# A change to a kernel

A Trainium2 kernel in raw Bass. Each change is traced through the code before it is run; then its result is given, and at the end why.

## The inputs

From the reference program:

~~~python
D_MODEL = 1024
BATCH = 1
SEQ = 1024
DEPTH = 1
DEC_BATCH = 1
DEC_SEQ = 512
PAST_LEN = 128
D_MIX = D_MODEL
D_RWKV = D_MIX // 2
RWKV_HEAD = 64
RWKV_HEADS = D_RWKV // RWKV_HEAD
D_HGRN = D_MIX - D_RWKV
HGRN_HEAD = 128
HGRN_HEADS = D_HGRN // HGRN_HEAD
DECAY_LORA = 64
AAA_LORA = 64
GATE_LORA = 128
HGRN_CHUNK = 32
N_GROUPS = 4
EXPERTS_PER_GROUP = 8
N_EXPERTS = N_GROUPS * EXPERTS_PER_GROUP
TOP_K_IN_GROUP = 2
D_EXPERT = 512
MOE_BLOCK = 128
NORM_EPS = 1e-6
HGRN_NORM_EPS = 1e-5
LNX_EPS = RWKV_HEAD * 1e-5
C_R = 0
C_K = C_R + D_RWKV
C_V = C_K + D_RWKV
C_WD = C_V + D_RWKV
C_AD = C_WD + 2 * DECAY_LORA
C_GD = C_AD + 2 * AAA_LORA
C_RWKV_END = C_GD + GATE_LORA
C_Q = C_RWKV_END
C_F = C_Q + D_HGRN
C_I = C_F + 2 * D_HGRN
C_G = C_I + D_HGRN
D_IN = C_G + D_HGRN
kernel_name = "hymba_rwkv7_hgrn2_hmoe_encoder"
~~~

The reference program's inputs, by name, type and shape:

~~~text
x_prompt: float32 [1, 1024, 1024]
x_sample: float32 [1, 512, 1024]
norm1_w: float32 [1, 1024]
w_in: float32 [1, 1024, 4480]
mu_shift: float32 [1, 1920]
rwkv_w0: float32 [1, 2, 512]
rwkv_w2: float32 [1, 2, 64, 512]
rwkv_a0: float32 [1, 2, 512]
rwkv_a2: float32 [1, 2, 64, 512]
rwkv_g2: float32 [1, 128, 512]
rwkv_k_k: float32 [1, 512]
rwkv_k_a: float32 [1, 512]
rwkv_r_k: float32 [1, 8, 64]
rwkv_lnx_w: float32 [1, 512]
rwkv_lnx_b: float32 [1, 512]
hgrn_lb: float32 [2, 2, 512]
hgrn_gnorm_w: float32 [1, 128]
w_out: float32 [1, 1024, 1024]
norm2_w: float32 [1, 1024]
router_group_w: float32 [1, 1024, 4]
router_group_b: float32 [1, 4]
router_expert_w: float32 [1, 1024, 32]
router_expert_b: float32 [1, 32]
moe_w_gate: float32 [1, 32, 1024, 512]
moe_w_up: float32 [1, 32, 1024, 512]
moe_w_down: float32 [1, 32, 512, 1024]
final_norm_w: float32 [1024]
~~~

## The kernel

This version passes the check below. Parts that the changes do not touch are left out, as marked.

~~~python
from contextlib import ExitStack
import numpy as np
import concourse.bass as bass
from concourse import mybir
F32 = mybir.dt.float32
I32 = mybir.dt.int32
U32 = mybir.dt.uint32
ALU = mybir.AluOpType
ACT = mybir.ActivationFunctionType
AX_X = mybir.AxisListType.X
P = 128
D = 1024
KT = D // P
SEQ_P, SEQ_S = 1024, 512
T = SEQ_P + SEQ_S
SPAN = 512
SPANS = T // SPAN
TILES = T // P
# ... lines 19 to 21 left out
RH = 64
PAIRS = DR // P
# ... lines 24 to 29 left out
NG, EG, NE, DE = 4, 8, 32, 512
KD = DE // P
NBLK = 2 * T // P + NE - 1
NBLK += NBLK % 2
NSLOT = NBLK + 3
SEGMENTS = ((0, SEQ_P // P), (SEQ_P // P, SEQ_S // P))
SPANS_P = SEQ_P // SPAN
def slot(d, s):
    return s if d == 0 or s >= SPANS_P else SPANS_P - 1 - s
def step_of(c):
    last = SEQ_P // CH - 1
    return last - c if c <= last else last + CHUNKS - c
WAY = (slice(None), slice(None, None, -1))
class Marks:
    def __init__(self, sem, names, base=0):
        self.sem, self.names, self.base, self.k = sem, names.split(), base, 0
    def inc(self, name):
        assert self.names[self.k] == name, (self.names[self.k], name)
        self.k = (self.k + 1) % len(self.names)
        return self.sem, 1
    def ago(self, name, step, back):
        return None if isinstance(step, int) and step < back else self.at(name, step - back)
    def at(self, name, step):
        return self.sem, step * len(self.names) + (self.base + self.names.index(name) + 1)
class Kernel:
    def __init__(self, nc, args, outs, upto):
        self.nc, self.a, self.outs, self.upto = nc, args, outs, upto
        self.ctx = ExitStack()
    def sem(self, name):
        return self.ctx.enter_context(self.nc.semaphore(name))
    def dram(self, name, shape, dt=F32):
        return self.nc.dram_tensor(name, shape, dt, kind="Internal").ap()
    def build(self):
        nc = self.nc
        with self.ctx:
            self.keep = self.ctx
            sb = lambda n, s, dt=F32: self.ctx.enter_context(nc.sbuf_tensor(n, s, dt))
# ... lines 67 to 74 stand in the diff
            self.kq = self.dram("kq", (2, PAIRS, 2, P, T))
            self.vtok = self.dram("vtok", (2, T, DR))
            self.itok = self.dram("itok", (2, T, DR))
            self.bonusv = self.dram("bonusv", (PAIRS, P, T))
            self.rgate = self.dram("rgate", (PAIRS, P, T))
            self.hgate = self.dram("hgate", (PAIRS, P, T))
            self.rdecay = self.dram("rdecay", (2, PAIRS, P, CHUNKS))
            self.hdecay = self.dram("hdecay", (2, PAIRS, P, CHUNKS))
            self.yT = self.dram("yT", (2, 2 * PAIRS, P, T))
            self.x1 = self.dram("x1", (T, D))
            self.h2 = self.dram("h2", (T, D))
            self.slots = self.dram("slots", (NSLOT * P, 2), U32)
            self.ytok = self.dram("ytok", (2 * T + P, D))
# ... lines 88 to 98 left out
            self.logits = sb("logits", [P, TILES, NG + NE])
# ... lines 100 to 104 left out
            with ExitStack() as ectx:
                wsb = lambda n, s: ectx.enter_context(nc.sbuf_tensor("e_" + n, s, F32))
                self.wg, self.wu = ([wsb(f"{n}{u}", [P, KT, DE]) for u in range(2)] for n in ("wg", "wu"))
                self.wd = [wsb(f"wd{u}", [P, KD, D]) for u in range(2)]
                self.wg_loaded, self.wu_loaded, self.wd_loaded = ([self.sem(f"e_{n}_loaded{u}") for u in range(2)]
                                                                  for n in ("wg", "wu", "wd"))
                if self.upto >= 7:
                    self.route()
                if self.upto >= 8:
                    self.experts()
            if self.upto >= 9:
                self.combine()
    def waits(self, eng, *waits):
        for w in waits:
            if w is not None:
# ... lines 120 to 129 stand in the diff
        eng.dma_start(dst[0, t0:t0 + SPAN, cols].rearrange("(i p) n -> p i n", p=P), tiles).then_inc(sem, 16)
        by_step = dst[1, :, cols].rearrange("(c k) n -> k c n", k=CH)
        for q in range(P // CH):
            first = step_of(s * CW + q)
            rows = by_step[:, first - (CW - P // CH):first + 1:P // CH][:, ::-1]
            eng.dma_start(rows, tiles[q * CH:(q + 1) * CH]).then_inc(sem, 16)
    def constants(self):
        nc = self.nc
        made = self.sem("const_made")
        with nc.Block() as block:
            @block.gpsimd
            def _(pool):
                nc.gpsimd.memset(self.ident[:], 0.0).then_inc(made, 1)
                nc.gpsimd.memset(self.headsum[:], 1.0).then_inc(made, 1)
                nc.gpsimd.memset(self.allsum[:], 1.0).then_inc(made, 1)
                pool.wait_ge(made, 3)
                nc.gpsimd.affine_select(out=self.ident[:], in_=self.ident[:], compare_op=ALU.not_equal, fill=1.0,
                                        base=0, pattern=[[-1, P]], channel_multiplier=1).then_inc(made, 1)
                nc.gpsimd.affine_select(out=self.headsum[:, 0:RH], in_=self.headsum[:, 0:RH], compare_op=ALU.is_gt,
                                        fill=0.0, base=RH, pattern=[[0, RH]], channel_multiplier=-1).then_inc(made, 1)
                nc.gpsimd.affine_select(out=self.headsum[:, RH:], in_=self.headsum[:, RH:], compare_op=ALU.is_ge,
                                        fill=0.0, base=-RH, pattern=[[0, RH]], channel_multiplier=1).then_inc(made, 1)
                pool.wait_ge(made, 6)
    def norm_in(self):
        nc = self.nc
        with ExitStack() as ctx:
# ... lines 156 to 159 left out
            ss = sb("n_ss", [P, 2])
            rt = sb("n_rt", [P, 2])
# ... lines 162 to 164 left out
            x_loaded = [self.sem(f"n_x_loaded{u}") for u in range(2)]
            w_loaded = self.sem("n_w_loaded")
            act = Marks(self.sem("n_act_done"), "squares root")
            dve = Marks(self.sem("n_dve_done"), "meansq inverse scaled turned")
            pe = Marks(self.sem("n_pe_done"), "transposed")
            eps = 1e-6
# ... lines 171 to 175 left out
            with nc.Block() as block:
                @block.sync
                def _(sp):
                    sp.sem_inc(dve.sem, 2 * 4)
                    with nc.allow_non_contiguous_dma(reason="a small weight, channel-major"):
                        sp.dma_start(w[:], self.a["norm1_w"][0].rearrange("(c p) -> p c", p=P)).then_inc(w_loaded, 16)
                    def load(src, k, t, u, turn):
                        self.hold_sp(sp, dve.at("scaled", t))
                        sp.dma_start(x[:, u], src[bass.ds(k * P, P), :]).then_inc(x_loaded[u], 16)
                    tiles(sp, load)
                @block.scalar
                def _(eng):
                    def squares(src, k, t, u, turn):
                        eng.wait_ge(x_loaded[u], turn * 16 + 16)
                        eng.wait_ge(*dve.at("meansq", t))
                        nc.scalar.activation(junk[:, u], x[:, u], ACT.Square,
                                             accum_out=ss[:, u:u + 1]).then_inc(*act.inc("squares"))
                        eng.wait_ge(*dve.at("meansq", t + 2))
                        nc.scalar.activation(rt[:, u:u + 1], rs[:, u:u + 1], ACT.Sqrt).then_inc(*act.inc("root"))
                    tiles(eng, squares)
                @block.vector
                def _(eng):
# ... lines 198 to 214 left out
                def _(eng):
                    def transposes(src, k, t, u, turn):
                        self.hold_pe(eng, dve.at("scaled", t + 2), dve.at("turned", t))
                        for c in range(KT):
                            last = nc.tensor.transpose(pt[u][:, c * P:(c + 1) * P], xs[:, u, c * P:(c + 1) * P],
                                                       self.ident[:])
                        last.then_inc(*pe.inc("transposed"))
                    tiles(eng, transposes)
    def project_rwkv(self):
# ... lines 224 to 226 left out
        at = [s * SPAN if s < SEQ_P // SPAN else s * SPAN + 2 for s in range(SPANS)]
        W = T + 2
        with ExitStack() as ctx:
            sb = lambda n, s, dt=F32: ctx.enter_context(nc.sbuf_tensor(n, s, dt))
            psum = lambda n: ctx.enter_context(nc.psum_tensor(n, [P, SPAN], F32))
# ... lines 232 to 240 left out
            sg, av, gi, gx, kd, bv = ([sb(f"r_{n}_{d}", [P, SPAN]) for d in range(2)]
# ... lines 242 to 255 left out
            params = self.sem("r_params")
# ... lines 257 to 277 left out
            with nc.Block() as block:
                @block.sync
                def _(sp):
# ... lines 281 to 356 left out
                    def norm(j):
                        for s in range(SPANS):
                            waits = [act_norm.at(f"sq{s}", j)]
                            if s:
                                waits.append(dve_norm.at(f"max{s - 1}", j))
                            self.hold_pe(eng, *waits)
                            nc.tensor.matmul(pn[:], self.headsum[:], ksq[:], start=True, stop=True
                                             ).then_inc(*pe_norm.inc(f"ss{s}"))
# ... lines 365 to 599 left out
                        nc.vector.tensor_tensor(bst[:], pg[:], mv, ALU.mult).then_inc(*dve_aux.inc("bonus"))
# ... lines 601 to 616 left out
    def mix_rwkv_project_hgrn(self):
        nc = self.nc
        a_in = self.a
        G = 2 * PAIRS
# ... lines 621 to 1083 left out
                    def join(m):
                        u = m % 2
                        self.waits(eng, dve_s.at("clamp2", m))
                        nc.vector.tensor_tensor(head[u][:, 1:], head[u][:, 1:], tail[u][:, :-1], ALU.add
                                                ).then_inc(*dve_s.inc("join"))
# ... lines 1089 to 1149 left out
    def mix_hgrn(self):
        nc = self.nc
        G = 2 * PAIRS
        NC = P // CH
        with ExitStack() as ctx:
# ... lines 1155 to 1189 left out
            with nc.Block() as block:
                @block.gpsimd
                def _(pool):
                    nc.gpsimd.memset(mask[:], 1.0).then_inc(filled, 1)
                    pool.wait_ge(filled, 1)
                    for q in range(NC):
                        r = slice(q * CH, (q + 1) * CH)
                        for d, sign in ((0, 1), (1, -1)):
                            m = mask[r, d, r]
                            nc.gpsimd.affine_select(out=m, in_=m, compare_op=ALU.is_ge, fill=0.0,
                                                    base=0, pattern=[[sign, CH]], channel_multiplier=-sign
# ... lines 1201 to 1204 left out
                def _(sp):
                    sp.dma_start(decay[:], self.hdecay.rearrange("d j p c -> p (d j) c")).then_inc(decay_loaded, 16)
                    def load(c):
# ... lines 1208 to 1228 left out
                def _(eng):
# ... lines 1230 to 1281 left out
                def _(eng):
# ... lines 1283 to 1292 left out
                def _(eng):
# ... lines 1294 to 1304 left out
                    nc.vector.tensor_tensor(to2[:, :, :, 0:1], step(1), step(2), ALU.mult).then_inc(spread, 1)
                    eng.wait_ge(spread, 4)
                    nc.vector.tensor_tensor(upto[:, :, :, 1:2], upto[:, :, :, 0:1], step(1), ALU.mult).then_inc(spread, 1)
                    nc.vector.tensor_copy(to3[:, :, :, 2:3], step(3)).then_inc(spread, 1)
                    nc.vector.tensor_tensor(to3[:, :, :, 1:2], step(2), step(3), ALU.mult).then_inc(spread, 1)
                    nc.vector.tensor_tensor(to3[:, :, :, 0:1], to2[:, :, :, 0:1], step(3), ALU.mult).then_inc(spread, 1)
                    eng.wait_ge(spread, 8)
                    nc.vector.tensor_tensor(upto[:, :, :, 2:3], upto[:, :, :, 1:2], step(2), ALU.mult).then_inc(spread, 1)
                    eng.wait_ge(spread, 9)
                    nc.vector.tensor_tensor(upto[:, :, :, 3:4], upto[:, :, :, 2:3], step(3), ALU.mult).then_inc(spread, 1)
                    eng.wait_ge(spread, 10)
                    by_chunk = lambda ap: ap.rearrange("p g (n t) -> p g n t", t=CH)
                    def scaled(c):
                        u = c % 2
                        self.waits(eng, (kq_loaded[u], (c // 2 + 1) * 32), pe_f.ago("T", c, 2))
# ... lines 1320 to 1329 left out
                        self.waits(eng, pe_o.ago("o", c, 3))
# ... lines 1331 to 1333 left out
                    def masked(c):
                        u = c % 2
                        self.waits(eng, pe_f.at("S", c), pe_o.ago("o", c, 2))
# ... lines 1337 to 1340 left out
                    def state(c):
                        self.waits(eng, pe_kv.at("kv", c), dve_y.ago("y", c, 1), pe_o.ago("o", c, 1))
# ... lines 1343 to 1345 left out
                        last.then_inc(*dve_y.inc("y"))
                    scaled(0)
                    masked(0)
                    scaled(1)
                    for c in range(TILES):
                        if c + 1 < TILES:
                            masked(c + 1)
                        state(c)
                        if c + 2 < TILES:
                            scaled(c + 2)
    def mixer_out(self):
        nc = self.nc
        a = self.a
# ... lines 1359 to 1592 stand in the diff
                                                ).then_inc(*dve_t.inc("meansq"))
                        self.waits(eng, act_t.at("root", t))
                        nc.vector.reciprocal(rq[:, u:u + 1], rq[:, u:u + 1]).then_inc(*dve_t.inc("inv"))
# ... lines 1596 to 1604 stand in the diff
        NJ = (XB - 1) // P
        with ExitStack() as ctx:
            sb = lambda n, s, dt=F32: ctx.enter_context(nc.sbuf_tensor("q_" + n, s, dt))
            count_i = sb("count_i", [P, NE], I32)
            count, below = sb("count", [P, NE]), sb("below", [P, NE])
            limit = sb("limit", [P, NJ])
            token = [sb(f"token{k}", [P, TILES, 2], U32) for k in range(2)]
            unused = sb("unused", [P, NSLOT, 2], U32)
            block_i, blocks_f = sb("block_i", [P, NBLK], I32), sb("blocks_f", [P, NBLK])
            ended = sb("ended", [P, NBLK, NE])
# ... lines 1615 to 1618 left out
            gmax, gmin, gsum, pg, inv, m1, m2, diff, e2, lowest = (
# ... lines 1620 to 1626 left out
            before = sb("before", [P, TILES + 1, NE])
            over = sb("over", [P, NE, NJ])
            dest = [sb(f"dest{k}", [P, TILES], U32) for k in range(2)]
            nb, end, base = (sb(n, [P, NE]) for n in ("nb", "end", "base"))
# ... lines 1631 to 1642 left out
            pe = Marks(self.sem("q_pe"), "rank tot")
# ... lines 1644 to 1649 left out
            wide = lambda ap, n: ap.unsqueeze(2).broadcast_to((P, TILES, n))
            each_tile = lambda ap, n: ap.unsqueeze(1).broadcast_to((P, TILES, n))
            with nc.Block() as block:
                @block.sync
                def _(sp):
                    self.load_gate_up(sp, 0, 0)
                    self.load_down(sp, 0, 0)
                    self.waits(sp, pool.at("unused", 0))
                    with nc.allow_non_contiguous_dma(reason="pairs of indices"):
                        sp.dma_start(self.slots.rearrange("(b p) o -> p b o", p=P), unused[:]).then_inc(cleared, 16)
                @block.gpsimd
                def _(eng):
# ... lines 1662 to 1671 left out
                    nc.gpsimd.affine_select(out=strict[:], in_=strict[:], compare_op=ALU.is_gt, fill=0.0, base=0,
                                            pattern=[[1, P]], channel_multiplier=-1).then_inc(*pool.inc("strict"))
# ... lines 1674 to 1681 left out
                def _(eng):
                    self.waits(eng, dve.at("gd", 0))
                    nc.scalar.activation(ge[:], gd[:], ACT.Exp).then_inc(*act.inc("ge"))
                    self.waits(eng, dve.at("diff", 0))
                    nc.scalar.activation(e2[:], diff[:], ACT.Exp).then_inc(*act.inc("e2"))
                @block.tensor
                def _(eng):
                    self.waits(eng, dve.at("picked", 0), pool.at("strict", 0))
                    flat = picked[:].rearrange("p t e -> p (t e)")
                    nc.tensor.matmul(ps_rank[:], strict[:], flat, start=True, stop=True).then_inc(*pe.inc("rank"))
                    nc.tensor.matmul(ps_tot[:], self.allsum[:], flat, start=True, stop=True).then_inc(*pe.inc("tot"))
                @block.vector
                def _(eng):
# ... lines 1695 to 1745 left out
                    v.tensor_scalar(inv[:], e2[:], 1.0, None, ALU.add).then_inc(*dve.inc("add"))
# ... lines 1747 to 1779 left out
                    v.tensor_scalar(base[:], base[:], float(P), None, ALU.mult).then_inc(*dve.inc("base"))
# ... lines 1781 to 1800 left out
                    v.tensor_scalar(expert_f[:], expert_f[:], float(NE - 1), None, ALU.min).then_inc(*dve.inc("last"))
# ... lines 1802 to 1810 left out
        for dst, name, loaded in ((self.wg, "moe_w_gate", self.wg_loaded), (self.wu, "moe_w_up", self.wu_loaded)):
# ... lines 1812 to 1814 left out
        src = self.a["moe_w_down"][0].rearrange("e (c p) n -> p (e c) n", p=P)[:, bass.ds(e * KD, KD)]
# ... lines 1816 to 1822 left out
            slots = sb("slots", [P, NSLOT, 2], U32)
# ... lines 1824 to 1897 left out
                    def turn(b, u, half):
                        self.hold_pe(eng, (x_loaded[u], half * 16 + 16),
                                     None if isinstance(b, int) else act_x.at("turned", b - 1),
                                     None if isinstance(b, int) else dve_x.at("turned", b - 1))
                        for c in range(KT):
                            last = nc.tensor.transpose(ps_t[:, c * P:(c + 1) * P], x[u][:, c:D:KT], self.ident[:])
                        last.then_inc(*pe_x.inc("turned"))
# ... lines 1905 to 1928 left out
                    def turn(b, u):
                        self.waits(eng, pe_x.at("turned", b), pe.at("up", b - 2))
                        nc.scalar.activation(xT[u][:, 0:512], ps_t[:, 0:512], ACT.Copy).then_inc(*act_x.inc("turned"))
# ... lines 1932 to 1942 left out
                    def turn(b, u):
                        self.waits(eng, pe_x.at("turned", b), pe.at("up", b - 2))
                        nc.vector.tensor_copy(xT[u][:, 512:], ps_t[:, 512:]).then_inc(*dve_x.inc("turned"))
# ... lines 1946 to 1953 left out
    def combine(self):
        nc = self.nc
        EPS = 1e-6
        with ExitStack() as ctx:
            sb = lambda n, s, dt=F32: ctx.enter_context(nc.sbuf_tensor("c_" + n, s, dt))
            AHEAD = 4
# ... lines 1960 to 1963 left out
            ss, rq = sb("ss", [P, TILES]), sb("rq", [P, TILES])
# ... lines 1965 to 1973 left out
                    def load(t):
                        u = t % AHEAD
                        self.waits(sp, dve.ago("out", t, AHEAD))
                        sp.dma_start(x1[u][:], self.x1[t * P:(t + 1) * P]).then_inc(x_loaded[u], 16)
                        for k in range(2):
                            sp.dma_start(y[k][u][:], self.ytok[k * T + t * P:k * T + (t + 1) * P]
                                         ).then_inc(x_loaded[u], 16)
# ... lines 1981 to 2042 left out
~~~

## The check

Each version is built for the chip and then run in the instruction-level simulator with its race detector on. The run must end, and the outputs must be finite and agree with the reference within bounds. A version can fail by a data race, a semaphore race, a deadlock, NaN or inf, wrong values, a read of memory that it has not written, or a refusal by the build. The simulator fills memory that was never written with NaN and refuses most reads of bytes that still belong to an earlier tile.

## Change 1, to the kernel above

~~~diff
--- before.py
+++ after.py
@@ -67,8 +67,6 @@
             self.ident = sb("ident", [P, P])
             self.headsum = sb("headsum", [P, P])
             self.allsum = sb("allsum", [P, P])
-            self.sp_turn = self.sem("sp_turn")
-            self.pe_turn = self.sem("pe_turn")
             self.pool_turn = self.sem("pool_turn")
             self.kb = self.dram("kb", (2, PAIRS, P, CHUNKS, 2 * CH))
             self.ar = self.dram("ar", (2, PAIRS, P, CHUNKS, 2 * CH))
@@ -120,10 +118,8 @@
                 eng.wait_ge(*w)
     def hold_sp(self, sp, *waits):
         self.waits(sp, *waits)
-        sp.sem_inc(self.sp_turn, 1)
     def hold_pe(self, pe, *waits):
         self.waits(pe, *waits)
-        pe.sem_inc(self.pe_turn, 1)
     def store_tokens(self, eng, dst, src, s, cols, sem):
         t0 = s * SPAN
         tiles = src[:].rearrange("p (i n) -> p i n", n=P)
@@ -1359,234 +1355,280 @@
         EPS_R, EPS_H, EPS_2 = RH * 1e-5, 1e-5, 1e-6
         KY = 2 * PAIRS
         ITEMS = KY * SPANS
+        GT = SPAN // P
+        RING_B, RING_G = 3, 2
         with ExitStack() as ctx:
             sb = lambda n, s, dt=F32: ctx.enter_context(nc.sbuf_tensor(n, s, dt))
+            psum = lambda n, s: ctx.enter_context(nc.psum_tensor("o_ps_" + n, s, F32))
             y = sb("o_y", [P, KY, T])
-            of, ob, bv, gt, sq, rt = ([sb(f"o_{n}{u}", [P, SPAN]) for u in range(2)]
-                                      for n in ("of", "ob", "bv", "gt", "sq", "rt"))
+            ob = [sb(f"o_ob{u}", [P, SPAN]) for u in range(RING_B)]
+            bv, gt = ([sb(f"o_{n}{u}", [P, SPAN]) for u in range(RING_G)] for n in ("bv", "gt"))
+            sq, inv = ([sb(f"o_{n}{u}", [P, SPAN]) for u in range(2)] for n in ("sq", "inv"))
+            gather = sb("o_gather", [P, KY, P])
+            spread = sb("o_spread", [P, KY, P])
+            eps = sb("o_eps", [P, 1])
             wout = sb("o_wout", [P, KY, D])
             wr = sb("o_wr", [P, KT, NG + NE])
             lnw, lnb, gn = sb("o_lnw", [P, PAIRS]), sb("o_lnb", [P, PAIRS]), sb("o_gn", [P, 1])
             n2w = sb("o_n2w", [P, D])
             rbias = sb("o_rbias", [P, NG + NE])
             x, x1, h2, h2T, junk = ([sb(f"o_{n}{u}", [P, D]) for u in range(2)] for n in ("x", "x1", "h2", "h2T", "j"))
-            ss, rq, rr = (sb("o_" + n, [P, 2]) for n in ("ss", "rq", "rr"))
-            ps_mean = ctx.enter_context(nc.psum_tensor("o_ps_mean", [P, SPAN], F32))
-            ps_ss = ctx.enter_context(nc.psum_tensor("o_ps_ss", [P, SPAN], F32))
-            ps_out = ctx.enter_context(nc.psum_tensor("o_ps_out", [P, D], F32))
-            ps_t = ctx.enter_context(nc.psum_tensor("o_ps_t", [P, D], F32))
-            ps_r = ctx.enter_context(nc.psum_tensor("o_ps_r", [P, NG + NE], F32))
+            ss, rq = (sb("o_" + n, [P, 2]) for n in ("ss", "rq"))
+            ps_mean, ps_ss, ps_wide = psum("mean", [P, SPAN]), psum("ss", [P, SPAN]), psum("wide", [P, SPAN])
+            ps_out = psum("out", [P, D])
+            ps_t = psum("t", [P, D])
+            ps_r = psum("r", [P, NG + NE])
             params = self.sem("o_params")
+            filled = self.sem("o_filled")
             wout_loaded = self.sem("o_wout_loaded")
-            loaded = [self.sem(f"o_loaded{u}") for u in range(2)]
+            y_loaded = [self.sem(f"o_y_loaded{u}") for u in range(RING_B)]
+            g_loaded = [self.sem(f"o_g_loaded{u}") for u in range(RING_G)]
             x_loaded = [self.sem(f"o_x_loaded{u}") for u in range(2)]
             x1_stored = [self.sem(f"o_x1_stored{u}") for u in range(2)]
             h2_stored = [self.sem(f"o_h2_stored{u}") for u in range(2)]
-            pe_r = Marks(self.sem("o_pe_r"), "mean")
-            pe_n = Marks(self.sem("o_pe_n"), "ss")
-            act_n = Marks(self.sem("o_act_n"), "sq root")
-            dve_a = Marks(self.sem("o_dve_a"), "sum centre")
-            dve_n = Marks(self.sem("o_dve_n"), "var inv norm scaled bonus gated")
+            pe_y = Marks(self.sem("o_pe_y"), "mean0 mean1 ss0 mean2 ss1 mean3 ss2 " + " ".join(
+                [f"ss{i}" for i in range(3, KY)] + [f"wide{i}" for i in range(KY)]))
+            act_y = Marks(self.sem("o_act_y"), " ".join([f"sq{i}" for i in range(KY)] + ["root"]))
+            dve_y = Marks(self.sem("o_dve_y"), "sum0 sum1 sum2 centre0 sum3 centre1 sum4 centre2 sum5 centre3 sum6 sum7 "
+                          "var inv " + " ".join(f"norm{i} shift{i} gated{i}" if i < PAIRS else f"norm{i} gated{i}"
+                                                for i in range(KY)))
             pe_t = Marks(self.sem("o_pe_t"), "out")
             pe_h = Marks(self.sem("o_pe_h"), "turned routed")
             act_t = Marks(self.sem("o_act_t"), "sq root")
             act_h = Marks(self.sem("o_act_h"), "turned")
             dve_t = Marks(self.sem("o_dve_t"), "x1 meansq inv h2")
-            dve_h = Marks(self.sem("o_dve_h"), "logits")
+            dve_l = Marks(self.sem("o_dve_logits"), "logits")
+            FILLED = 9
             is_r = lambda n: n % KY < PAIRS
-            rank = lambda n: n // KY * PAIRS + n % KY
-            loads = [4 if is_r(n) else 3 for n in range(ITEMS)]
-            loads_by = [sum(loads[n % 2:n + 1:2]) * 16 for n in range(ITEMS)]
+            of = lambda marks, name, n: marks.at(f"{name}{n % KY}", n // KY) if n >= 0 else None
+            span = lambda n: slice(n // KY * SPAN, (n // KY + 1) * SPAN)
             src = lambda t: a["x_prompt"][0, t * P:(t + 1) * P] if t * P < SEQ_P else \
                 a["x_sample"][0, t * P - SEQ_P:(t + 1) * P - SEQ_P]
-            def schedule(item, tile):
+            def g_by(n):
+                return 16 * sum(2 if is_r(m) else 1 for m in range(n % RING_G, n + 1, RING_G))
+            def schedule(measure, solve, finish, half0, half1, routed):
                 for s in range(SPANS + 1):
-                    for i in range(KY):
-                        if s < SPANS:
-                            item(KY * s + i)
-                        if s and i % 2:
-                            tile((s - 1) * (SPAN // P) + i // 2)
-                tile(TILES)
+                    pieces = [(p, GT * (s - 1) + j) for j in range(GT) for p in (half0, half1, routed)] if s else []
+                    if s == SPANS:
+                        slots = []
+                    else:
+                        slots = [(measure, KY * s + i) for i in range(KY)] + [(solve, s)] + \
+                                [(finish, KY * s + i) for i in range(KY)]
+                    done = 0
+                    for k, (f, n) in enumerate(slots):
+                        f(n)
+                        while done < len(pieces) * (k + 1) // len(slots):
+                            pieces[done][0](pieces[done][1])
+                            done += 1
+                    for p, t in pieces[done:]:
+                        p(t)
+                half0(TILES)
+                routed(TILES)
             with nc.Block() as block:
+                @block.gpsimd
+                def _(pool):
+                    nc.gpsimd.memset(gather[:], 0.0).then_inc(filled, 1)
+                    nc.gpsimd.memset(spread[:], 0.0).then_inc(filled, 1)
+                    nc.gpsimd.memset(eps[:], EPS_H).then_inc(filled, 1)
+                    pool.wait_ge(filled, 3)
+                    flat = gather[:].rearrange("p i m -> p (i m)")
+                    for h in range(2):
+                        nc.gpsimd.memset(flat[RH * h:RH * h + RH, h:h + PAIRS * (P + 2):P + 2], 1.0 / RH).then_inc(filled, 1)
+                    pool.wait_ge(filled, 5)
+                    m = PAIRS * P + 2 * PAIRS
+                    nc.gpsimd.memset(flat[:, m::P + 1], 1.0 / P).then_inc(filled, 1)
+                    pool.wait_ge(filled, 6)
+                    nc.gpsimd.memset(eps[0:2 * PAIRS], EPS_R).then_inc(filled, 1)
+                    two = spread[:, 0:PAIRS].rearrange("p i (h c) -> p i h c", h=2)
+                    nc.gpsimd.affine_select(out=two, in_=two, compare_op=ALU.not_equal, fill=1.0, base=0,
+                                            pattern=[[-2, PAIRS], [-1, 2], [0, RH]], channel_multiplier=1
+                                            ).then_inc(filled, 1)
+                    one = spread[:, PAIRS:]
+                    nc.gpsimd.affine_select(out=one, in_=one, compare_op=ALU.not_equal, fill=1.0, base=-2 * PAIRS,
+                                            pattern=[[-1, PAIRS], [0, P]], channel_multiplier=1).then_inc(filled, 1)
                 @block.sync
                 def _(sp):
+                    def load_y(n):
+                        if n >= ITEMS:
+                            return
+                        s, i, u = n // KY, n % KY, n % RING_B
+                        b = slice(slot(1, s) * SPAN, (slot(1, s) + 1) * SPAN)
+                        self.waits(sp, of(dve_y, "sum", n - RING_B))
+                        sp.dma_start(y[:, i, span(n)], self.yT[0, i, :, span(n)]).then_inc(y_loaded[u], 16)
+                        sp.dma_start(ob[u][:], self.yT[1, i, :, b]).then_inc(y_loaded[u], 16)
+                    def load_g(n):
+                        if n >= ITEMS:
+                            return
+                        i, u = n % KY, n % RING_G
+                        self.waits(sp, of(dve_y, "gated", n - RING_G))
+                        if is_r(n):
+                            sp.dma_start(bv[u][:], self.bonusv[i, :, span(n)]).then_inc(g_loaded[u], 16)
+                            sp.dma_start(gt[u][:], self.rgate[i, :, span(n)]).then_inc(g_loaded[u], 16)
+                        else:
+                            sp.dma_start(gt[u][:], self.hgate[i - PAIRS, :, span(n)]).then_inc(g_loaded[u], 16)
+                    def load_x(t):
+                        if t < TILES:
+                            self.waits(sp, dve_t.ago("x1", t, 2))
+                            sp.dma_start(x[t % 2][:], src(t)).then_inc(x_loaded[t % 2], 16)
+                    def half0(t):
+                        if t:
+                            u = (t - 1) % 2
+                            self.waits(sp, dve_t.at("h2", t - 1))
+                            sp.dma_start(self.h2[(t - 1) * P:t * P], h2[u][:]).then_inc(h2_stored[u], 16)
+                    def half1(t):
+                        self.waits(sp, dve_t.at("x1", t))
+                        sp.dma_start(self.x1[t * P:(t + 1) * P], x1[t % 2][:]).then_inc(x1_stored[t % 2], 16)
+                        load_x(t + 2)
+                    for n in range(2):
+                        load_y(n)
                     with nc.allow_non_contiguous_dma(reason="small weights"):
                         for dst, w in ((lnw[:], a["rwkv_lnx_w"][0].rearrange("(t p) -> p t", p=P)),
                                        (lnb[:], a["rwkv_lnx_b"][0].rearrange("(t p) -> p t", p=P)),
-                                       (gn[:], a["hgrn_gnorm_w"][0].rearrange("(p o) -> p o", o=1)),
-                                       (n2w[:], a["norm2_w"].partition_broadcast(P)),
+                                       (gn[:], a["hgrn_gnorm_w"][0].rearrange("(p o) -> p o", o=1))):
+                            sp.dma_start(dst, w).then_inc(params, 16)
+                        for n in range(2, RING_B):
+                            load_y(n)
+                        for n in range(RING_G):
+                            load_g(n)
+                        sp.dma_start(wout[:], a["w_out"][0].rearrange("(k p) n -> p k n", p=P)).then_inc(wout_loaded, 16)
+                        for dst, w in ((n2w[:], a["norm2_w"].partition_broadcast(P)),
                                        (rbias[:, 0:NG], a["router_group_b"].partition_broadcast(P)),
                                        (rbias[:, NG:], a["router_expert_b"].partition_broadcast(P)),
                                        (wr[:, :, 0:NG], a["router_group_w"][0].rearrange("(c p) n -> p c n", p=P)),
                                        (wr[:, :, NG:], a["router_expert_w"][0].rearrange("(c p) n -> p c n", p=P))):
                             sp.dma_start(dst, w).then_inc(params, 16)
-                    def load(n):
-                        u, s, i = n % 2, n // KY, n % KY
-                        if n >= 2:
-                            self.hold_sp(sp, dve_n.at("gated", n - 2))
-                        t = slice(s * SPAN, (s + 1) * SPAN)
-                        b = slice(slot(1, s) * SPAN, (slot(1, s) + 1) * SPAN)
-                        sp.dma_start(of[u][:], self.yT[0, i, :, t]).then_inc(loaded[u], 16)
-                        sp.dma_start(ob[u][:], self.yT[1, i, :, b]).then_inc(loaded[u], 16)
-                        if is_r(n):
-                            sp.dma_start(bv[u][:], self.bonusv[i, :, t]).then_inc(loaded[u], 16)
-                            sp.dma_start(gt[u][:], self.rgate[i, :, t]).then_inc(loaded[u], 16)
-                        else:
-                            sp.dma_start(gt[u][:], self.hgate[i - PAIRS, :, t]).then_inc(loaded[u], 16)
-                        if n == 1:
-                            sp.dma_start(wout[:], a["w_out"][0].rearrange("(k p) n -> p k n", p=P)
-                                         ).then_inc(wout_loaded, 16)
-                    def tile(t):
-                        u = t % 2
-                        if t == TILES:
-                            return
-                        if t == 0:
-                            load_x(0)
-                        if t + 1 < TILES:
-                            load_x(t + 1)
-                        self.hold_sp(sp, dve_t.at("x1", t))
-                        sp.dma_start(self.x1[t * P:(t + 1) * P], x1[u][:]).then_inc(x1_stored[u], 16)
-                        self.hold_sp(sp, dve_t.at("h2", t))
-                        sp.dma_start(self.h2[t * P:(t + 1) * P], h2[u][:]).then_inc(h2_stored[u], 16)
-                    def load_x(t):
-                        if t >= 2:
-                            self.hold_sp(sp, dve_t.at("x1", t - 2))
-                        sp.dma_start(x[t % 2][:], src(t)).then_inc(x_loaded[t % 2], 16)
-                    load(0)
-                    load(1)
-                    schedule(lambda n: load(n + 2) if n + 2 < ITEMS else None, tile)
+                    load_x(0)
+                    load_x(1)
+                    schedule(lambda n: load_y(n + RING_B), lambda s: None, lambda n: load_g(n + RING_G),
+                             half0, half1, lambda t: None)
                     for u in range(2):
                         sp.wait_ge(x1_stored[u], TILES // 2 * 16)
                         sp.wait_ge(h2_stored[u], TILES // 2 * 16)
                 @block.tensor
                 def _(eng):
+                    eng.wait_ge(filled, FILLED)
                     def mean(n):
-                        u = n % 2
-                        if is_r(n):
-                            self.waits(eng, dve_a.at("sum", n), dve_a.at("centre", n - 1) if n else None)
-                            nc.tensor.matmul(ps_mean[:], self.headsum[:], of[u][:], start=True, stop=True
-                                             ).then_inc(*pe_r.inc("mean"))
-                    def item(n):
-                        u = n % 2
-                        self.waits(eng, act_n.at("sq", n), dve_n.ago("var", n, 1))
-                        nc.tensor.matmul(ps_ss[:], (self.headsum if is_r(n) else self.allsum)[:], sq[u][:],
-                                         start=True, stop=True).then_inc(*pe_n.inc("ss"))
-                        if n + 1 < ITEMS:
+                        self.waits(eng, of(dve_y, "sum", n), of(dve_y, "centre", n - 1) if n % KY else
+                                   of(dve_y, "centre", n - KY + PAIRS - 1))
+                        nc.tensor.matmul(ps_mean[:], self.headsum[:], y[:, n % KY, span(n)], start=True, stop=True
+                                         ).then_inc(*pe_y.inc(f"mean{n % KY}"))
+                    def square(n):
+                        i, s = n % KY, n // KY
+                        self.waits(eng, of(act_y, "sq", n), dve_y.ago("var", s, 1) if i == 0 else None)
+                        nc.tensor.matmul(ps_ss[:], gather[:, i], sq[n % 2][:], start=i == 0, stop=i == KY - 1
+                                         ).then_inc(*pe_y.inc(f"ss{i}"))
+                    def measure(n):
+                        i = n % KY
+                        if i == 0:
+                            mean(n)
                             mean(n + 1)
-                    def out(t):
+                            return
+                        square(n - 1)
+                        if i + 1 < PAIRS:
+                            mean(n + 1)
+                    def solve(s):
+                        square(KY * s + KY - 1)
+                    def finish(n):
+                        i, s = n % KY, n // KY
+                        self.waits(eng, dve_y.at("inv", s), of(dve_y, "norm", n - 1))
+                        nc.tensor.matmul(ps_wide[:], spread[:, i], inv[s % 2][:], start=True, stop=True
+                                         ).then_inc(*pe_y.inc(f"wide{i}"))
+                    def half(t, h):
+                        for k in range(KY):
+                            last = nc.tensor.matmul(ps_out[:, h * SPAN:(h + 1) * SPAN], y[:, k, t * P:(t + 1) * P],
+                                                    wout[:, k, h * SPAN:(h + 1) * SPAN], start=k == 0, stop=k == KY - 1)
+                        return last
+                    def half0(t):
                         if t == 0:
                             eng.wait_ge(wout_loaded, 16)
-                        s = t * P // SPAN
-                        self.waits(eng, dve_n.at("gated", KY * (s + 1) - 1), dve_t.ago("x1", t, 1))
-                        for half in range(2):
-                            for k in range(KY):
-                                last = nc.tensor.matmul(ps_out[:, half * SPAN:(half + 1) * SPAN],
-                                                        y[:, k, t * P:(t + 1) * P],
-                                                        wout[:, k, half * SPAN:(half + 1) * SPAN],
-                                                        start=k == 0, stop=k == KY - 1)
-                        last.then_inc(*pe_t.inc("out"))
-                    def route(t):
-                        u = t % 2
-                        self.waits(eng, dve_t.at("h2", t), act_h.ago("turned", t, 1))
-                        for c in range(KT):
-                            last = nc.tensor.transpose(ps_t[:, c * P:(c + 1) * P], h2[u][:, c * P:(c + 1) * P],
-                                                       self.ident[:])
-                        last.then_inc(*pe_h.inc("turned"))
-                        self.waits(eng, act_h.at("turned", t), dve_h.ago("logits", t, 1), (params, 16 * 8))
-                        for c in range(KT):
-                            last = nc.tensor.matmul(ps_r[:], h2T[u][:, c * P:(c + 1) * P], wr[:, c], start=c == 0,
-                                                    stop=c == KT - 1)
-                        last.then_inc(*pe_h.inc("routed"))
-                    def tile(t):
                         if t < TILES:
-                            out(t)
-                        if t:
-                            route(t - 1)
-                    mean(0)
-                    schedule(item, tile)
-                @block.scalar
-                def _(eng):
-                    def item(n):
-                        u = n % 2
-                        self.waits(eng, dve_a.at("centre", n), pe_n.ago("ss", n, 2))
-                        nc.scalar.activation(sq[u][:], of[u][:], ACT.Square).then_inc(*act_n.inc("sq"))
-                        self.waits(eng, dve_n.at("var", n))
-                        nc.scalar.activation(rt[u][:], rt[u][:], ACT.Sqrt).then_inc(*act_n.inc("root"))
-                    def tile(t):
+                            self.waits(eng, dve_y.at(f"gated{KY - 1}", t * P // SPAN), dve_t.ago("x1", t, 1))
+                            half(t, 0)
                         if t:
                             turn(t - 1)
                         if t == TILES:
                             return
+                    def half1(t):
+                        half(t, 1).then_inc(*pe_t.inc("out"))
+                    def turn(t):
+                        self.waits(eng, dve_t.at("h2", t), act_h.ago("turned", t, 1))
+                        for c in range(KT):
+                            last = nc.tensor.transpose(ps_t[:, c * P:(c + 1) * P], h2[t % 2][:, c * P:(c + 1) * P],
+                                                       self.ident[:])
+                        last.then_inc(*pe_h.inc("turned"))
+                    def routed(t):
+                        if t == 0:
+                            return
+                        t -= 1
+                        self.waits(eng, act_h.at("turned", t), dve_l.ago("logits", t, 1), (params, 16 * 8))
+                        for c in range(KT):
+                            last = nc.tensor.matmul(ps_r[:], h2T[t % 2][:, c * P:(c + 1) * P], wr[:, c], start=c == 0,
+                                                    stop=c == KT - 1)
+                        last.then_inc(*pe_h.inc("routed"))
+                    schedule(measure, solve, finish, half0, half1, routed)
+                @block.scalar
+                def _(eng):
+                    def measure(n):
+                        self.waits(eng, of(dve_y, "centre" if is_r(n) else "sum", n), of(pe_y, "ss", n - 2))
+                        nc.scalar.activation(sq[n % 2][:], y[:, n % KY, span(n)], ACT.Square
+                                             ).then_inc(*act_y.inc(f"sq{n % KY}"))
+                    def solve(s):
+                        self.waits(eng, dve_y.at("var", s))
+                        nc.scalar.activation(inv[s % 2][:], inv[s % 2][:], ACT.Sqrt).then_inc(*act_y.inc("root"))
+                    def half0(t):
+                        if t:
+                            self.waits(eng, pe_h.at("turned", t - 1), pe_h.ago("routed", t - 1, 2))
+                            nc.scalar.activation(h2T[(t - 1) % 2][:], ps_t[:], ACT.Copy).then_inc(*act_h.inc("turned"))
+                    def half1(t):
                         u = t % 2
                         self.waits(eng, dve_t.at("x1", t), dve_t.ago("meansq", t, 2))
                         nc.scalar.activation(junk[u][:], x1[u][:], ACT.Square, accum_out=ss[:, u:u + 1]
                                              ).then_inc(*act_t.inc("sq"))
                         self.waits(eng, dve_t.at("meansq", t))
                         nc.scalar.activation(rq[:, u:u + 1], rq[:, u:u + 1], ACT.Sqrt).then_inc(*act_t.inc("root"))
-                    def turn(t):
-                        self.waits(eng, pe_h.at("turned", t), pe_h.ago("routed", t, 2))
-                        nc.scalar.activation(h2T[t % 2][:], ps_t[:], ACT.Copy).then_inc(*act_h.inc("turned"))
-                    schedule(item, tile)
+                    schedule(measure, solve, lambda n: None, half0, half1, lambda t: None)
                 @block.vector
                 def _(eng):
-                    eng.wait_ge(params, 16 * 8)
+                    eng.wait_ge(filled, FILLED)
                     split = lambda ap: ap.rearrange("p (c k) -> p c k", k=CH)
                     def add(n):
-                        u = n % 2
-                        eng.wait_ge(loaded[u], loads_by[n])
-                        nc.vector.tensor_tensor(split(of[u][:]), split(of[u][:]), split(ob[u][:])[:, ::-1], ALU.add
-                                                ).then_inc(*dve_a.inc("sum"))
-                    def centre(n):
-                        u = n % 2
+                        u, v = n % RING_B, split(y[:, n % KY, span(n)])
+                        eng.wait_ge(y_loaded[u], 32 * (n // RING_B + 1))
+                        nc.vector.tensor_tensor(v, v, split(ob[u][:])[:, ::-1], ALU.add
+                                                ).then_inc(*dve_y.inc(f"sum{n % KY}"))
+                    def measure(n):
+                        i = n % KY
+                        if i == 0:
+                            add(n)
+                            add(n + 1)
+                        if i + 2 < KY:
+                            add(n + 2)
                         if is_r(n):
-                            self.waits(eng, pe_r.at("mean", rank(n)))
-                            nc.vector.scalar_tensor_tensor(of[u][:], ps_mean[:], -1.0 / RH, of[u][:], ALU.mult, ALU.add
-                                                           ).then_inc(*dve_a.inc("centre"))
-                        else:
-                            self.waits(eng, dve_a.at("sum", n))
-                            nc.vector.tensor_copy(rr[:, 1:2], gn[:]).then_inc(*dve_a.inc("centre"))
-                    def item(n):
-                        u, s, i = n % 2, n // KY, n % KY
-                        self.waits(eng, pe_n.at("ss", n), dve_n.ago("norm", n, 2))
-                        nc.vector.tensor_scalar(rt[u][:], ps_ss[:], 1.0 / (RH if is_r(n) else P),
-                                                EPS_R if is_r(n) else EPS_H, ALU.mult, ALU.add
-                                                ).then_inc(*dve_n.inc("var"))
-                        if n + 1 < ITEMS:
-                            add(n + 1)
-                        self.waits(eng, act_n.at("root", n))
-                        nc.vector.reciprocal(rt[u][:], rt[u][:]).then_inc(*dve_n.inc("inv"))
-                        if n + 1 < ITEMS:
-                            centre(n + 1)
-                        self.waits(eng, dve_n.at("inv", n))
-                        w = lnw[:, i:i + 1] if is_r(n) else gn[:]
-                        nc.vector.scalar_tensor_tensor(of[u][:], of[u][:], w, rt[u][:], ALU.mult, ALU.mult
-                                                       ).then_inc(*dve_n.inc("norm"))
-                        self.waits(eng, dve_n.at("norm", n))
+                            v = y[:, i, span(n)]
+                            self.waits(eng, of(pe_y, "mean", n))
+                            nc.vector.scalar_tensor_tensor(v, ps_mean[:], -1.0 / RH, v, ALU.mult, ALU.add
+                                                           ).then_inc(*dve_y.inc(f"centre{i}"))
+                    def solve(s):
+                        r = inv[s % 2][:]
+                        self.waits(eng, pe_y.at(f"ss{KY - 1}", s), pe_y.ago(f"wide{KY - 1}", s, 2))
+                        nc.vector.tensor_scalar(r, ps_ss[:], eps[:], None, ALU.add).then_inc(*dve_y.inc("var"))
+                        self.waits(eng, act_y.at("root", s))
+                        nc.vector.reciprocal(r, r).then_inc(*dve_y.inc("inv"))
+                    def finish(n):
+                        i, u = n % KY, n % RING_G
+                        v = y[:, i, span(n)]
+                        self.waits(eng, of(pe_y, "wide", n), (params, 16 * 8))
+                        nc.vector.scalar_tensor_tensor(v, v, lnw[:, i:i + 1] if is_r(n) else gn[:], ps_wide[:], ALU.mult,
+                                                       ALU.mult).then_inc(*dve_y.inc(f"norm{i}"))
+                        self.waits(eng, of(dve_y, "norm", n), (g_loaded[u], g_by(n)))
                         if is_r(n):
-                            nc.vector.tensor_scalar(of[u][:], of[u][:], lnb[:, i:i + 1], None, ALU.add
-                                                    ).then_inc(*dve_n.inc("scaled"))
-                            self.waits(eng, dve_n.at("scaled", n))
-                            nc.vector.tensor_tensor(of[u][:], of[u][:], bv[u][:], ALU.add
-                                                    ).then_inc(*dve_n.inc("bonus"))
-                            self.waits(eng, dve_n.at("bonus", n))
-                            nc.vector.tensor_tensor(y[:, i, s * SPAN:(s + 1) * SPAN], of[u][:], gt[u][:], ALU.mult
-                                                    ).then_inc(*dve_n.inc("gated"))
-                        else:
-                            nc.vector.tensor_tensor(y[:, i, s * SPAN:(s + 1) * SPAN], of[u][:], gt[u][:], ALU.mult
-                                                    ).then_inc(dve_n.sem, 3)
-                            for name in ("scaled", "bonus", "gated"):
-                                dve_n.inc(name)
-                    def tile(t):
-                        if t < TILES:
-                            norm(t)
-                        if t:
-                            self.waits(eng, pe_h.at("routed", t - 1))
-                            nc.vector.tensor_tensor(self.logits[:, t - 1], ps_r[:], rbias[:], ALU.add
-                                                    ).then_inc(*dve_h.inc("logits"))
-                    def norm(t):
+                            nc.vector.scalar_tensor_tensor(v, v, lnb[:, i:i + 1], bv[u][:], ALU.add, ALU.add
+                                                           ).then_inc(*dve_y.inc(f"shift{i}"))
+                            self.waits(eng, of(dve_y, "shift", n))
+                        nc.vector.tensor_tensor(v, v, gt[u][:], ALU.mult).then_inc(*dve_y.inc(f"gated{i}"))
+                    def half1(t):
                         u = t % 2
-                        self.waits(eng, pe_t.at("out", t), (x_loaded[u], (t // 2 + 1) * 16),
-                                   (x1_stored[u], t // 2 * 16))
+                        self.waits(eng, pe_t.at("out", t), (x_loaded[u], (t // 2 + 1) * 16), (x1_stored[u], t // 2 * 16))
                         nc.vector.tensor_tensor(x1[u][:], ps_out[:], x[u][:], ALU.add).then_inc(*dve_t.inc("x1"))
                         self.waits(eng, act_t.at("sq", t))
                         nc.vector.tensor_scalar(rq[:, u:u + 1], ss[:, u:u + 1], 1.0 / D, EPS_2, ALU.mult, ALU.add
@@ -1596,9 +1638,12 @@
                         self.waits(eng, dve_t.at("inv", t), (h2_stored[u], t // 2 * 16))
                         nc.vector.scalar_tensor_tensor(h2[u][:], x1[u][:], rq[:, u:u + 1], n2w[:], ALU.mult, ALU.mult
                                                        ).then_inc(*dve_t.inc("h2"))
-                    add(0)
-                    centre(0)
-                    schedule(item, tile)
+                    def routed(t):
+                        if t:
+                            self.waits(eng, pe_h.at("routed", t - 1))
+                            nc.vector.tensor_tensor(self.logits[:, t - 1], ps_r[:], rbias[:], ALU.add
+                                                    ).then_inc(*dve_l.inc("logits"))
+                    schedule(measure, solve, finish, lambda t: None, half1, routed)
     def route(self):
         nc = self.nc
         XB = SEQ_P + SEQ_S
~~~

### Trace

1. The hunks in order.
- Hunk 1 drops semaphores `sp_turn` and `pe_turn`. Hunk 2 drops the `sem_inc` on them in `hold_sp` and `hold_pe`.
- Hunk 3 rewrites `mixer_out`. It normalises in place in `y`. The rings are `ob` (3) and `bv`, `gt` (2). `gather`, `spread`, `eps` and `ps_wide` are new, the Marks `pe_y`, `act_y`, `dve_y` and `dve_l` and `schedule` are new, and Pool fills the constants.
- Hunk 4 moves the logits add into `routed`.

2. Does a kept wait depend on the removed increments? `self.waits(sp, *waits)` and its `hold_pe` twin remain and still issue `eng.wait_ge(*w)`. In `norm_in`, `dve.at("scaled", t)` still precedes the load on SP. No printed line waits on either turn semaphore. A direct use in the omitted lines cannot be seen.

3. PSUM space. `mean`, `ss` and `wide` take one 2 KiB bank each. `out` and `t` take two each, and `r` takes one: 8 of 8 banks. Any printed PSUM tensor still alive here? The others sit in their own `ExitStack`, so it fits as far as printed. SBUF: eleven span buffers replace twelve (-2048 B), `gather` and `spread` add 8192 B, and `rt` and `rr` go. Growth is about 6 KiB, on a section of about 159,000 B. That is small.

4. Constants. `PAIRS` = 4, `KY` = 8.
- In `flat[..., h:h + 520:130]` the elements are h, h+130, h+260, h+390, so block i has column 2i+h set to 1/64 on half h.
- `flat[:, 520::129]` gives 520, 649, 778, 907: block i = 4..7, columns 8..11, value 1/128. The next index, 1036, is past 1024.
- `two`: p - 2i - h = 0 fills 1. `one`: p - 8 - i = 0 fills 1. These rows match the gather columns.
- Rows 12..127 of `ps_ss` are sums with zero weights, thus 0. `eps` there is 1e-5, so the square root and reciprocal stay finite and `spread` multiplies them by 0. `eps[0:8]` holds `EPS_R`.

5. Pool ordering. Memsets make `filled` 3, then wait 3. Two head memsets make 5, then wait 5. The hgrn memset makes 6, then wait 6. The eps memset and two selects make 9, and `FILLED = 9`. Each overwrite follows a wait for the full memset, as the Trainium skill's "GPSIMD Engine Reference" asks where cores might overlap. The two selects touch disjoint halves of `spread`. PE and DVE both wait for 9. ACT touches none of these tensors directly. `two` has three free dims and a three-entry pattern. The Trainium skill does not give a limit that this breaks.

6. Do the Marks names follow program order?
- PE: `measure(0)` gives mean0 mean1; 1: ss0 mean2; 2: ss1 mean3; 3: ss2; 4..7: ss3..ss6; solve: ss7; finish: wide0..7. This equals the string.
- DVE: 0: sum0 sum1 sum2 centre0; 1: sum3 centre1; 2: sum4 centre2; 3: sum5 centre3; 4: sum6; 5: sum7; then var inv; then norm/shift/gated for i<4 and norm/gated for the rest. Equal, with 34 names.
- ACT: sq0..7 root. `pe_h`: `half0(t)` gives turned(t-1), `routed(t)` gives routed(t-1). All asserts hold.

7. Loads. `load_y(n)` waits for sum(n-3), then posts 32 on `y_loaded[n%3]`, and DVE waits `32 * (n // 3 + 1)`. n=0: 32; n=10 (slot 1): 128, and its loads 1, 4, 7, 10 make 128; n=23: 256. At most one item is open per semaphore, so no partial count can satisfy a wait. `g_by`: n=0: 32; n=4: 96 (0, 2, 4 are rwkv); n=6: 112; n=8: 144. `load_g(n)` waits for gated(n-2). `params` has 3+5 DMAs = 128, the awaited value.

8. In-place `y`, item 1. sum1 waits for its DMAs. mean1 waits for sum1 and centre0. centre1 waits for mean1. sq1 waits for centre1. ss1 waits for sq1. var waits for ss7. norm1 waits for wide1, which waited for inv. So both the ACT reader and the PE reader finish before norm writes. shift waits for norm, gated waits for shift. Item 5 skips the centre: ACT waits for sum5, and gated waits for norm5. Could the DVE RAW rest on queue order alone? Each such pair has a wait or a cross-engine chain, so the vector page's stale-read warning is met.

9. Single PSUM buffers. mean(8) waits for centre at index 8-8+3 = 3, the last centre of span 0. For n=0 the index is -5, giving None. ss0 of span s waits for var(s-1). wide(n) waits for norm(n-1), and wide of 8 waits for norm7 of span 0. `ps_out`: `half0(t)` waits for x1(t-1), and `half1(t)` follows it on PE, so the second bank is covered too. `ps_t` waits for act turned(t-1), `ps_r` for logits(t-1). No bank has two engines at once. The `ps_ss` group opens at i=0 and closes at i=7; the matmuls between go to other banks, so its bits are left alone.

10. `inv[s%2]`: var waits for wide7 of s-2, root for var, the reciprocal for root, wide for inv. `sq[n%2]`: ACT waits for ss(n-2). h2[u]: DVE writes tile t after out(t), and turn(t-2) ran in `half0(t-1)`, earlier on PE, whose matmuls complete in program order. The h2 store of t-2 is awaited by `h2_stored`, t//2*16. h2T: ACT waits for routed(t-1-2), the buffer's last reader.

11. Deadlock? Span 1 has 17 slots and 12 pieces: k=0 gives 0, k=1 gives `half0(0)`, k=2 gives `half1(0)`, k=16 reaches 12.
- At k=2 DVE runs `measure(10)` with add(12); SP issued load_y(12) in `measure(9)`. Generally DVE needs load n+2, and SP issued it at n-1.
- SP then waits for x1(0), DVE for out(0), PE for centre10 at most, which DVE has already passed.
- At span start, add 8, 9, 10 use loads from measures 5, 6, 7.
- In finish, load_g(n) was issued two finishes earlier, across spans too.
- x loads: `half1(t)` issues t+2. `half0(t)` on SP waits for h2(t-1), made a piece earlier.
- ACT solve waits for var, which needs ss7, which needs sq7: all in earlier code.
The last round has no slots, and `half0(12)`, `routed(12)` finish tile 11. SP waits for 96 on each store semaphore: six tiles per buffer. No cycle.

12. Values. `(v * lnw) * wide`, `(v + lnb) + bv`, `* gt` is the old formula. The 1/64 and 1/128 factors moved into `gather`. `slot(1, s)` and the reversed chunk view are kept. `scalar_tensor_tensor` takes one PSUM input and `tensor_scalar` takes an fp32 `[P,1]` scalar, both legal. Spreading `inv` through an fp32 identity-like matmul should stay within tolerance.

13. Weighing. No fault came out. The riskiest new access is the in-place norm write of `y` after ACT and PE readers. It is closed by `self.waits(eng, of(pe_y, "wide", n), (params, 16 * 8))` together with PE's wait on `inv`. Residual risk lies in omitted lines: a use of the removed turn semaphores, or another live PSUM tensor. The forecast is a pass.

Verdict before the run: it passes the check (chance of passing: 84 in 100).

### Result

The version passed the check. It also gave the right result on a Trainium2 chip.

## Why change 1 passed

A near version failed with a data race:

~~~text
RaceCondition: Serialization hazard (Pool instruction with Q7 core 0 writing SBUF partitions 64-79 then Pool instruction with Q7 core 4 writing SBUF partitions 64-79): the earlier instruction is Pool instruction #110 and engine Pool is only synchronized with Pool instructions through #108 when the current instruction issues; two Q7 cores both reading, or both writing, the same 16 SBUF partitions at the same time can corrupt data and hang the Pool engine (seen on trn2 hardware). Make the Pool engine wait for the earlier instruction's completion before it issues the current one.
Earlier instruction:
[cut]
~~~

From that version to this one:

~~~diff
--- before.py
+++ after.py
@@ -1399,5 +1399,5 @@
             dve_t = Marks(self.sem("o_dve_t"), "x1 meansq inv h2")
             dve_l = Marks(self.sem("o_dve_logits"), "logits")
-            FILLED = 3 + 2 * PAIRS + PAIRS + 3
+            FILLED = 9
             is_r = lambda n: n % KY < PAIRS
             of = lambda marks, name, n: marks.at(f"{name}{n % KY}", n // KY) if n >= 0 else None
@@ -1432,10 +1432,11 @@
                     nc.gpsimd.memset(eps[:], EPS_H).then_inc(filled, 1)
                     pool.wait_ge(filled, 3)
-                    for i in range(PAIRS):
-                        for h in range(2):
-                            nc.gpsimd.memset(gather[RH * h:RH * h + RH, i, 2 * i + h:2 * i + h + 1], 1.0 / RH
-                                             ).then_inc(filled, 1)
-                        m = 2 * PAIRS + i
-                        nc.gpsimd.memset(gather[:, PAIRS + i, m:m + 1], 1.0 / P).then_inc(filled, 1)
+                    flat = gather[:].rearrange("p i m -> p (i m)")
+                    for h in range(2):
+                        nc.gpsimd.memset(flat[RH * h:RH * h + RH, h:h + PAIRS * (P + 2):P + 2], 1.0 / RH).then_inc(filled, 1)
+                    pool.wait_ge(filled, 5)
+                    m = PAIRS * P + 2 * PAIRS
+                    nc.gpsimd.memset(flat[:, m::P + 1], 1.0 / P).then_inc(filled, 1)
+                    pool.wait_ge(filled, 6)
                     nc.gpsimd.memset(eps[0:2 * PAIRS], EPS_R).then_inc(filled, 1)
                     two = spread[:, 0:PAIRS].rearrange("p i (h c) -> p i h c", h=2)
~~~

The weakest place is the Pool fill of `gather`. A Pool instruction counts its Q7 cores from its operand's start partition. The head memset with h = 1 starts at partition 64, so core 0 writes 64-79. A memset over all partitions starts at 0, so core 4 writes 64-79.

The near version issued both kinds in one loop after only `pool.wait_ge(filled, 3)`. Its message names exactly this pair of cores. Pool instruction #110 is likely the first h = 1 memset, and the later one likely `gather[:, PAIRS + i, m:m + 1]`; the cut text does not confirm it. Different columns do not help: the message's rule concerns two cores on the same 16 partitions.

Here strided views fold the twelve small memsets into three. The two head memsets cover 0-63 and 64-127, so they share no partitions. `pool.wait_ge(filled, 5)` then completes both before `flat[:, m::P + 1]` is issued. The earlier wait for 3 separates the full memsets from the one that starts at 64. After that memset every Pool operand in this block starts at partition 0, so the core map stays the same. The count 3 + 2 + 1 + 3 equals `FILLED = 9`.

For an rwkv item the in-place updates of `y` are closed by the wait chain sum, mean, centre, sq, ss, var, root, inv, wide, norm, shift, gated.

The trace in hindsight. Step 5 met the deciding waits but only partly closed the risk. It never maps cores from the start partition, nor says why `wait_ge(filled, 5)` must precede the full memset. It credits the GPSIMD page for overwrites, while that page speaks of reads of another core's data; the write/write rule comes from the message.

Step 7 is false: "n=4: 96 (0, 2, 4 are rwkv)". Item 4 is hgrn and adds one load: 80. "n=6: 112" is 96, and "n=8: 144" is 128. The loads issued match those values.

Step 11 is false in "made a piece earlier": `half1(t-1)` is two pieces before `half0(t)`, with `routed(t-1)` between.

Steps 2 and 3 rested on left-out lines; the build and run settle both doubts. The pass also supports step 12's tolerance guess.

To carry over. When small Pool memsets with different start partitions fill one SBUF region, map the Q7 cores from each operand's start, and check for a completion wait wherever two instructions put different cores on the same 16 partitions, even in disjoint columns.
